# Moving the rank-count matmuls of the MoE router to an earlier slot, one trip later, in the TensorE loop of the output-projection phase

A Trainium2 kernel in raw Bass, reviewed for correctness before it was run.

## The reference

~~~python
import math
import jax, jax.numpy as jnp
from jax import lax
import numpy as np
D_MODEL = 1024
BATCH = 1
SEQ = 2048
DEPTH = 1
HEAD_DIM = 64
DIFF_HEADS = 4
DIFF_V_DIM = 2 * HEAD_DIM
SWA_Q_HEADS = 8
SWA_KV_HEADS = 2
SWA_GROUP = SWA_Q_HEADS // SWA_KV_HEADS
WINDOW = 128
Q_BLOCK = 128
ROPE_THETA = 10000.0
N_GROUPS = 4
EXPERTS_PER_GROUP = 8
N_EXPERTS = N_GROUPS * EXPERTS_PER_GROUP
TOP_K_IN_GROUP = 2
EXPERT_FF = 512
EXPERT_BLOCK = 256
EPS = 1e-6
NEG = -1e30
DIFF_QK_COLS = DIFF_HEADS * 2 * HEAD_DIM
DIFF_V_COLS = DIFF_HEADS * DIFF_V_DIM
SWA_Q_COLS = SWA_Q_HEADS * HEAD_DIM
SWA_KV_COLS = SWA_KV_HEADS * HEAD_DIM
IN_COLS = 2 * DIFF_QK_COLS + DIFF_V_COLS + SWA_Q_COLS + 2 * SWA_KV_COLS
MIX_WIDTH = DIFF_V_COLS + SWA_Q_COLS
SPLITS = [DIFF_QK_COLS, 2 * DIFF_QK_COLS, 2 * DIFF_QK_COLS + DIFF_V_COLS,
          2 * DIFF_QK_COLS + DIFF_V_COLS + SWA_Q_COLS,
          2 * DIFF_QK_COLS + DIFF_V_COLS + SWA_Q_COLS + SWA_KV_COLS]
kernel_name = "hymba_diffattn_swasink_hiermoe"
def rms_norm(x, g):
    xf = x.astype(jnp.float32)
    y = xf * lax.rsqrt(jnp.mean(xf * xf, axis=-1, keepdims=True) + EPS)
    return (y * g.astype(jnp.float32)).astype(x.dtype)
def rope_tables(seq):
    inv = 1.0 / (ROPE_THETA ** (jnp.arange(0, HEAD_DIM, 2, dtype=jnp.float32) / HEAD_DIM))
    ang = jnp.arange(seq, dtype=jnp.float32)[:, None] * inv[None, :]
    return jnp.cos(ang), jnp.sin(ang)
def apply_rope(x, cos, sin):
    half = x.shape[-1] // 2
    shape = (1, x.shape[1]) + (1,) * (x.ndim - 3) + (half,)
    c = cos.reshape(shape).astype(x.dtype)
    s = sin.reshape(shape).astype(x.dtype)
    x1, x2 = x[..., :half], x[..., half:]
    return jnp.concatenate([x1 * c - x2 * s, x1 * s + x2 * c], axis=-1)
def diff_attention(q, k, v, lam, subln_g, lambda_init):
    B, S = q.shape[0], q.shape[1]
    nq = S // Q_BLOCK
    scale = HEAD_DIM ** -0.5
    qb = q.reshape(B, nq, Q_BLOCK, DIFF_HEADS, 2, HEAD_DIM).transpose(1, 0, 2, 3, 4, 5)
    kpos = jnp.arange(S)
    def block(args):
        qblk, i = args
        s = jnp.einsum('bqhcd,bkhcd->bhcqk', qblk, k).astype(jnp.float32) * scale
        qpos = i * Q_BLOCK + jnp.arange(Q_BLOCK)
        causal = kpos[None, :] <= qpos[:, None]
        p = jax.nn.softmax(jnp.where(causal, s, NEG), axis=-1)
        a = p[:, :, 0] - lam * p[:, :, 1]
        return jnp.einsum('bhqk,bkhd->bqhd', a.astype(v.dtype), v)
    o = lax.map(block, (qb, jnp.arange(nq)))
    o = o.transpose(1, 0, 2, 3, 4).reshape(B, S, DIFF_HEADS, DIFF_V_DIM)
    o = rms_norm(o, subln_g) * (1.0 - lambda_init)
    return o.reshape(B, S, DIFF_V_COLS)
def swa_sink_attention(q, k, v, sinks):
    B, S = q.shape[0], q.shape[1]
    nb = S // WINDOW
    scale = HEAD_DIM ** -0.5
    qb = q.reshape(B, nb, WINDOW, SWA_KV_HEADS, SWA_GROUP, HEAD_DIM)
    def with_prev(t):
        t = t.reshape(B, nb, WINDOW, SWA_KV_HEADS, HEAD_DIM)
        prev = jnp.concatenate([jnp.zeros_like(t[:, :1]), t[:, :-1]], axis=1)
        return jnp.concatenate([prev, t], axis=2)
    kw, vw = with_prev(k), with_prev(v)
    s = jnp.einsum('bnqkgd,bnjkd->bnkgqj', qb, kw).astype(jnp.float32) * scale
    qi = jnp.arange(WINDOW)[:, None]
    kj = jnp.arange(2 * WINDOW)[None, :]
    rel = qi + WINDOW - kj
    band = (rel >= 0) & (rel < WINDOW)
    blk = jnp.arange(nb)[:, None, None]
    valid = band[None] & ((blk * WINDOW + kj[None] - WINDOW) >= 0)
    s = jnp.where(valid[None, :, None, None], s, NEG)
    sink = jnp.broadcast_to(
        sinks.astype(jnp.float32).reshape(SWA_KV_HEADS, SWA_GROUP)[None, None, :, :, None, None],
        s.shape[:-1] + (1,))
    p = jax.nn.softmax(jnp.concatenate([s, sink], axis=-1), axis=-1)[..., :-1]
    o = jnp.einsum('bnkgqj,bnjkd->bnqkgd', p.astype(v.dtype), vw)
    return o.reshape(B, S, SWA_Q_COLS)
def hier_moe(xn, w_rg, b_rg, w_re, b_re, w_gate, w_up, w_down):
    B, S, D = xn.shape
    T = B * S
    xt = xn.reshape(T, D)
    pg = jax.nn.softmax((xt @ w_rg).astype(jnp.float32) + b_rg.astype(jnp.float32), axis=-1)
    p_top, g_idx = lax.top_k(pg, 1)
    el = ((xt @ w_re).astype(jnp.float32) + b_re.astype(jnp.float32)).reshape(T, N_GROUPS, EXPERTS_PER_GROUP)
    el_sel = jnp.take_along_axis(el, g_idx[:, :, None], axis=1)[:, 0]
    v2, i2 = lax.top_k(el_sel, TOP_K_IN_GROUP)
    gates = jax.nn.softmax(v2, axis=-1) * p_top
    expert_id = (g_idx * EXPERTS_PER_GROUP + i2).astype(jnp.int32)
    A = T * TOP_K_IN_GROUP
    NB = -(-A // EXPERT_BLOCK) + N_EXPERTS
    P = NB * EXPERT_BLOCK
    e_flat = expert_id.reshape(A)
    g_flat = gates.reshape(A)
    tok_flat = jnp.arange(A, dtype=jnp.int32) // TOP_K_IN_GROUP
    order = jnp.argsort(e_flat)
    e_s, g_s, tok_s = e_flat[order], g_flat[order], tok_flat[order]
    counts = jnp.bincount(e_flat, length=N_EXPERTS).astype(jnp.int32)
    start = jnp.cumsum(counts) - counts
    padded = ((counts + EXPERT_BLOCK - 1) // EXPERT_BLOCK) * EXPERT_BLOCK
    pad_end = jnp.cumsum(padded)
    pad_start = pad_end - padded
    dest = pad_start[e_s] + (jnp.arange(A, dtype=jnp.int32) - start[e_s])
    slot_tok = jnp.full((P,), T, jnp.int32).at[dest].set(tok_s)
    slot_gate = jnp.zeros((P,), jnp.float32).at[dest].set(g_s)
    block_start = jnp.arange(NB, dtype=jnp.int32) * EXPERT_BLOCK
    block_expert = jnp.minimum(jnp.searchsorted(pad_end, block_start, side='right'),
                               N_EXPERTS - 1).astype(jnp.int32)
    x_pad = jnp.concatenate([xt, jnp.zeros((1, D), xt.dtype)], axis=0)
    xs = x_pad[slot_tok].reshape(NB, EXPERT_BLOCK, D)
    def run_block(args):
        xb, e = args
        h = jax.nn.silu(xb @ w_gate[e]) * (xb @ w_up[e])
        return h @ w_down[e]
    ys = lax.map(run_block, (xs, block_expert)).reshape(P, D)
    out = jnp.zeros((T + 1, D), jnp.float32).at[slot_tok].add(ys.astype(jnp.float32) * slot_gate[:, None])[:T]
    return out.reshape(B, S, D).astype(xn.dtype)
def setup_inputs(seed: int = 0) -> dict:
    key = jax.random.key(seed)
    ks = jax.random.split(key, 20)
    f32 = jnp.float32
    L, D = DEPTH, D_MODEL
    nrm = lambda k, shape, s: jax.random.normal(k, shape, f32) * s
    return {
        "x": nrm(ks[0], (BATCH, SEQ, D), 1.0),
        "norm1_g": 1.0 + nrm(ks[1], (L, D), 0.05),
        "w_in": nrm(ks[2], (L, D, IN_COLS), D ** -0.5),
        "lambda_q1": nrm(ks[3], (L, HEAD_DIM), 0.1),
        "lambda_k1": nrm(ks[4], (L, HEAD_DIM), 0.1),
        "lambda_q2": nrm(ks[5], (L, HEAD_DIM), 0.1),
        "lambda_k2": nrm(ks[6], (L, HEAD_DIM), 0.1),
        "subln_g": 1.0 + nrm(ks[7], (L, DIFF_V_DIM), 0.05),
        "sinks": nrm(ks[8], (L, SWA_Q_HEADS), 0.5),
        "w_out": nrm(ks[9], (L, MIX_WIDTH, D), MIX_WIDTH ** -0.5),
        "norm2_g": 1.0 + nrm(ks[10], (L, D), 0.05),
        "w_router_group": nrm(ks[11], (L, D, N_GROUPS), D ** -0.5),
        "b_router_group": nrm(ks[12], (L, N_GROUPS), 0.01),
        "w_router_expert": nrm(ks[13], (L, D, N_EXPERTS), D ** -0.5),
        "b_router_expert": nrm(ks[14], (L, N_EXPERTS), 0.01),
        "w_gate": nrm(ks[15], (L, N_EXPERTS, D, EXPERT_FF), D ** -0.5),
        "w_up": nrm(ks[16], (L, N_EXPERTS, D, EXPERT_FF), D ** -0.5),
        "w_down": nrm(ks[17], (L, N_EXPERTS, EXPERT_FF, D), EXPERT_FF ** -0.5),
        "final_g": 1.0 + nrm(ks[18], (D,), 0.05),
    }
def reference(x, norm1_g, w_in, lambda_q1, lambda_k1, lambda_q2, lambda_k2, subln_g, sinks,
              w_out, norm2_g, w_router_group, b_router_group, w_router_expert, b_router_expert,
              w_gate, w_up, w_down, final_g):
    B, S, D = x.shape
    cos, sin = rope_tables(S)
    for l in range(DEPTH):
        lambda_init = 0.8 - 0.6 * math.exp(-0.3 * l)
        n1 = rms_norm(x, norm1_g[l])
        qkv = n1 @ w_in[l]
        dq, dk, dv, sq, sk, sv = jnp.split(qkv, SPLITS, axis=-1)
        dq = apply_rope(dq.reshape(B, S, DIFF_HEADS, 2, HEAD_DIM), cos, sin)
        dk = apply_rope(dk.reshape(B, S, DIFF_HEADS, 2, HEAD_DIM), cos, sin)
        dv = dv.reshape(B, S, DIFF_HEADS, DIFF_V_DIM)
        lam = (jnp.exp(jnp.sum(lambda_q1[l].astype(jnp.float32) * lambda_k1[l].astype(jnp.float32)))
               - jnp.exp(jnp.sum(lambda_q2[l].astype(jnp.float32) * lambda_k2[l].astype(jnp.float32)))
               + lambda_init)
        o_diff = diff_attention(dq, dk, dv, lam, subln_g[l], lambda_init)
        sq = apply_rope(sq.reshape(B, S, SWA_Q_HEADS, HEAD_DIM), cos, sin)
        sk = apply_rope(sk.reshape(B, S, SWA_KV_HEADS, HEAD_DIM), cos, sin)
        sv = sv.reshape(B, S, SWA_KV_HEADS, HEAD_DIM)
        o_swa = swa_sink_attention(sq, sk, sv, sinks[l])
        x = x + jnp.concatenate([o_diff, o_swa], axis=-1) @ w_out[l]
        n2 = rms_norm(x, norm2_g[l])
        x = x + hier_moe(n2, w_router_group[l], b_router_group[l], w_router_expert[l],
                         b_router_expert[l], w_gate[l], w_up[l], w_down[l])
    return rms_norm(x, final_g)
_drawn_inputs = setup_inputs
def setup_inputs(seed=0):
    import zlib
    import numpy as np
    out = dict(_drawn_inputs(seed))
    spreads = {}
    factors = {'lambda_q2': 200.0,
     'sinks': 25.583,
     'b_router_group': 3.837,
     'b_router_expert': 3.902,
     'lambda_q1': 2.896}
    for name, (base, spread) in spreads.items():
        noise = np.random.default_rng([zlib.crc32(name.encode()), seed]).standard_normal(out[name].shape)
        drawn = base * np.exp(spread * noise) if base else spread * noise
        out[name] = __import__('jax').numpy.asarray(drawn.astype(out[name].dtype))
    for name, factor in factors.items():
        out[name] = (out[name] * factor).astype(out[name].dtype)
    return out
~~~

## The kernel before

This version passed the check below.

Parts that the change does not touch are left out, as marked.

~~~python
import math
from contextlib import ExitStack
import numpy as np
import concourse.bass as bass
from concourse import mybir
F32 = mybir.dt.float32
F32R = mybir.dt.float32r
BF16 = mybir.dt.bfloat16
I32 = mybir.dt.int32
ALU = mybir.AluOpType
ACT = mybir.ActivationFunctionType
AX = mybir.AxisListType
P = 128
D = 1024
KD = D // P
SEQ = 2048
TILES = SEQ // P
HD = 64
DIFF_HEADS = 4
SWA_HEADS = 8
KV_HEADS = 2
IN_COLS = 2304
ROPE_HEADS = 26
QK_BLOCKS = ROPE_HEADS // 2
V_COLS = 640
EPS = 1e-6
NEG = -1e30
# ... lines 28 to 46 left out
def projection(nc, sem, x, norm1_g, w_in, rope, ident_d, ident, power, passed, qk_d, v_d):
    with ExitStack() as ctx:
        def sb(name, shape, dt=F32):
            return ctx.enter_context(nc.sbuf_tensor(name, shape, dt))
        def ps(name, shape):
            return ctx.enter_context(nc.psum_tensor(name, shape, F32))
# ... lines 53 to 76 left out
        RAWS = len(raw)
        PIECE = P
        W_PIECES = IN_COLS // PIECE
# ... lines 80 to 104 left out
        GROUPS = [(0, 512, 0, 8, 0, 0), (512, 512, 8, 8, 2, 1), (1024, 512, None, 0, 0, 2),
                  (1536, 512, 16, 8, 0, 3), (2048, 256, 24, 2, 2, 1)]
        BATCH = [(0, 4), (4, 4), (8, 4), (12, 1)]
        with nc.Block() as block:
# ... lines 109 to 205 left out
            def _(dve):
# ... lines 207 to 224 left out
                def tile(t, s):
# ... lines 226 to 230 left out
                    LOWS = ((4, 7), (7, 11), (11, 16), (16, W_PIECES), (W_PIECES, W_PIECES))
# ... lines 232 to 338 left out
WO_PARTS = 4
WO_SPLITS = KD * WO_PARTS
def attention(nc, sem, qk_d, v_d, lambdas, sinks, ident, passed, masks_d, o_d, mix_d, acc_d, n2_d, slots_d, empty_d,
              w_out, wo_hi, wo_lo, wo_raw, wo_split):
    LAG = 6
    RING = 7
    BUFS = 3
    KEEP = 4
    CHUNK = 512
    DV = 2 * HD
    CHUNKS = SEQ // CHUNK
    PAIRS_SWA = SWA_HEADS // 2
    Q0, K0, V0 = 2 * DIFF_HEADS, 2 * DIFF_HEADS + PAIRS_SWA, DIFF_HEADS * DV
    DIFF_ORDER = [(h, i) for h in range(DIFF_HEADS - 1) for i in range(TILES)]
    DIFF_ORDER += [(DIFF_HEADS - 1, i) for i in range(1, TILES)] + [(DIFF_HEADS - 1, 0)]
    WORK = sum(i + 1 for _, i in DIFF_ORDER)
# ... lines 355 to 361 left out
    STEPS = []
# ... lines 363 to 370 left out
    N = len(STEPS)
    ROWS = len(ORDER)
    DIFF = [n for n in range(N) if STEPS[n][0] == "diff"]
    NEEDS = {min(n for n in DIFF if STEPS[n][1] == h and STEPS[n][2] * P // CHUNK >= c): (h, c)
             for h in range(DIFF_HEADS) for c in range(CHUNKS)}
    FIRST = {m: min(n for n in range(N) if STEPS[n][5] == m) for m in range(ROWS)}
    LAST = {m: max(n for n in range(N) if STEPS[n][5] == m) for m in range(ROWS)}
    ENDS = {n: m for m, n in LAST.items()}
    STATS = [7 if ORDER[m][0] == "window" else 6 if LAST[m] > FIRST[m] else 1 for m in range(ROWS)]
    STAT_END = [sum(STATS[:m + 1]) for m in range(ROWS)]
    LONG = [m for m in range(ROWS) if LAST[m] > FIRST[m]]
    PLACE = [sum(ORDER[k][0] == ORDER[m][0] for k in range(m)) for m in range(ROWS)]
    POOLED = set()
    COMBINED = [sum(n in DIFF and n not in POOLED for n in range(u + 1)) for u in range(N)]
    HALVED = [sum(n in POOLED for n in range(u + 1)) for u in range(N)]
    SLOTS = N + LAG + 4
    LAMBDA_INIT = 0.8 - 0.6 * math.exp(-0.3 * 0)
    LAMBDA_AT = 3
    assert RING > LAG > LAMBDA_AT + 1
    with ExitStack() as ctx:
        def sb(name, shape, dt=F32):
            return ctx.enter_context(nc.sbuf_tensor(name, shape, dt))
        def ps(name, shape):
            return ctx.enter_context(nc.psum_tensor(name, shape, F32))
# ... lines 395 to 435 left out
        LOAD = 5 * 16
        swa_in = [sem("p2_swa_in0"), sem("p2_swa_in1")]
        SWA_LOAD = 7 * 16
# ... lines 439 to 460 left out
        with nc.Block() as block:
# ... lines 462 to 523 left out
            def _(act):
# ... lines 525 to 535 left out
                for n in range(SLOTS):
                    if ENDS.get(n - 1) in LONG:
                        m = ENDS[n - 1]
                        a, b = FIRST[m], LAST[m] + 1
                        act.wait_ge(stat_step, STAT_END[m] - 4)
                        if ORDER[m][0] == "window":
# ... lines 542 to 559 left out
                    if n - LAG - 1 in ENDS:
                        m = ENDS[n - LAG - 1]
                        act.wait_ge(pv_done, LAST[m] + 3)
                        if ORDER[m][0] == "window":
                            t = ORDER[m][2]
# ... lines 565 to 602 left out
            def _(dve):
# ... lines 604 to 622 left out
                def row_maximum(m):
                    a, b, end = FIRST[m], LAST[m] + 1, STAT_END[m]
                    dve.wait_ge(max_ready, b)
                    if ORDER[m][0] == "window":
# ... lines 627 to 637 left out
                def row_scale(m):
                    a, b, end = FIRST[m], LAST[m] + 1, STAT_END[m]
                    if m in LONG:
                        dve.wait_ge(fac_ready, LONG.index(m) + 1)
# ... lines 642 to 684 left out
            def _(pe):
# ... lines 686 to 726 left out
                def times_v(u):
# ... lines 728 to 739 left out
                    else:
                        for b in range(w // P):
                            mm = pe.matmul(o_ps[:, 0:DV], aT[:, u % 2, b * P:(b + 1) * P], v[:, h % 2, j // P + b, :],
                                           start=(u == FIRST[m] and b == 0), stop=(u == LAST[m] and b == w // P - 1))
                    mm.then_inc(pv_done, 1)
                for pair in range(0, SLOTS, 2):
# ... lines 746 to 753 left out
N_GROUPS = 4
N_EXPERTS = 32
PER_GROUP = N_EXPERTS // N_GROUPS
LOGITS = N_GROUPS + N_EXPERTS
SLOT_BLOCKS = SEQ // P
LISTED = N_EXPERTS * SLOT_BLOCKS
def output_projection(nc, sem, x, o_d, mix_d, wo_hi, wo_lo, wo_raw, wo_split, subln_g, norm2_g, w_rg, b_rg, w_re, b_re,
                      ident, power, tables_d, n2_d, acc_d, slots_d, starts, ends, w_d, wg, wu,
                      hi_ready, lo_ready, next_raw, raw_in):
    LAMBDA_INIT = 0.8 - 0.6 * math.exp(-0.3 * 0)
    DV = 2 * HD
    DK = DIFF_HEADS
    G, E = N_GROUPS, N_EXPERTS
    PAD = 8
    TOPK = 2
    EARLY = 8
    LAST = TILES - 1
    with ExitStack() as ctx:
        def sb(name, shape, dt=F32):
            return ctx.enter_context(nc.sbuf_tensor(name, shape, dt))
        def ps(name, shape):
            return ctx.enter_context(nc.psum_tensor(name, shape, F32))
# ... lines 776 to 834 left out
        oT_ps = ps("oT_ps", [P, DK, P])
        lg_ps = [small_ps[:, 0:LOGITS]] * LAST + [proj[:, 0, 0, 0:LOGITS]]
        rank_ps = [small_ps[:, 64:64 + E]] * LAST + [proj[:, 1, 0, 0:E]]
        spare = proj[:, 0, 1, 0:P]
        count_ps = proj[0:E, 1, 1, 0:1]
# ... lines 840 to 875 left out
        CONSTS = 16 * 5
        CHOOSE = 12
        PLACE = 12
        PLACED = TILES * PLACE
        with nc.Block() as block:
            @block.vector
            def _(dve):
# ... lines 883 to 952 left out
                def place(t, s):
                    base = t * PLACE
                    dve.wait_ge(counted, t + 1)
                    if t < LAST:
                        dve.tensor_tensor(before[:, 1 - s, :], before[:, s, :], both[:, s, :], ALU.add)
                    dve.tensor_tensor(prod[:, :, :], hot[:, s, :, :],
# ... lines 959 to 992 left out
                    dve.wait_ge(place_step, PLACED + 2)
                    dve.tensor_scalar(nb[0:E, :], nb_i[0:E, :], 1.0, None, ALU.max).then_inc(place_step, 1)
                    dve.wait_ge(counted, TILES + 2)
                    dve.tensor_copy(start_row[:, :], start_ps).then_inc(place_step, 1)
                    dve.wait_ge(place_step, PLACED + 4)
                    dve.tensor_copy(starts[0:1, :], start_row[:, :]).then_inc(place_step, 1)
                    dve.tensor_scalar(end_row[:, :], start_row[:, 1:], -1.0, None, ALU.add).then_inc(place_step, 1)
                    dve.wait_ge(place_step, PLACED + 6)
                    dve.tensor_copy(ends[0:1, :], end_row[:, :])
                low_swa(0, 0)
                dve.wait_ge(early_in, 16)
                dve.tensor_scalar(go[:, :], go_bc[:, :], 1.0 - LAMBDA_INIT, None, ALU.mult).then_inc(go_ready, 1)
                dve.wait_ge(go_ready, 1)
                sub_norm(0, 0)
                low_o(0, 0)
                sub_norm(1, 1)
                low_swa(1, 1)
                for t in range(TILES):
                    s = t % 2
                    residual(t, s)
                    if t < LAST:
                        low_o(t + 1, 1 - s)
                    if t == 0:
                        dve.wait_ge(table_in, 32)
                        dve.tensor_copy(tri[:, :], tri_f[:, :])
                        dve.memset(ones[:, :], 1.0)
                        dve.memset(before[:, :, :], 0.0)
                        dve.memset(lg[:, :, G:PAD], -3.0 * MAX_TOK)
                        dve.tensor_copy(tok_i[:, :], consts[:, 2, 0:TILES]).then_inc(tables_ready, 1)
                        dve.wait_ge(tables_ready, 1)
                        dve.wait_ge(const_in, CONSTS)
                    dve.wait_ge(h_ready, t + 1)
                    normalize(t, s)
                    if t + 2 < TILES:
                        sub_norm(t + 2, s)
                        low_swa(t + 2, s)
                    if 1 <= t <= EARLY:
                        low_w(t - 1)
                    if t >= 1:
                        choose(t - 1, 1 - s)
                    if t >= 2:
                        place(t - 2, s)
                place(LAST - 1, 1 - LAST % 2)
                choose(LAST, LAST % 2)
                place(LAST, LAST % 2)
                block_table()
            @block.scalar
            def _(act):
                def square_o(t, s):
                    act.wait_ge(tile_in[s], 32 * (t // 2 + 1))
                    if t >= 1:
                        act.wait_ge(oss_ready, DK * t)
                    if t >= 2:
                        act.wait_ge(onorm_ready, t - 1)
                    for hd in range(DK):
                        act.activation(osq[:, hd, :], o_raw[:, s, hd, :], ACT.Square, scale=1.0 / math.sqrt(DV),
                                       accum_out=oss[:, s, hd:hd + 1]).then_inc(oss_ready, 1)
                def high_swa(t, s):
                    if t == 0:
                        act.wait_ge(tile_in[s], 32)
                    if t >= 2:
                        act.wait_ge(proj_ready, t - 1)
                    act.copy(mixT_hi[:, s, DK:, :], swaT[:, s, :, :]).then_inc(swa_high, 1)
                def high_o(t, s):
                    act.wait_ge(o_turned, t + 1)
                    act.copy(mixT_hi[:, s, 0:DK, :], oT_ps[:, :, :]).then_inc(o_high, 1)
                def high_w(k):
                    act.wait_ge(early_raw[k % 2], 16 * (k // 2 + 1))
                    raw = wo_raw[:, k % 2, :].rearrange("p (a b) -> p a b", a=(2, 4, 1)[k // 4])
                    act.copy(piece((wg[0], wu[0]), k), raw).then_inc(hi_ready, 1)
                def turned_n2(t, s):
                    act.wait_ge(n2_turned, t + 1)
                    act.copy(n2T[:, s, :, :], n2t_ps[:, :, :]).then_inc(n2T_ready, 1)
                def gate_exps(t, s):
                    act.wait_ge(choose_step, t * CHOOSE + 8)
                    if t >= 2:
                        act.wait_ge(place_step, (t - 1) * PLACE)
                    if t >= 1:
                        act.wait_ge(gate_exp, 2 * t)
                    act.activation(gexp[:, :], lg[:, s, 0:G], ACT.Exp, bias=ngmax[:, s:s + 1],
                                   accum_out=gsum[:, s:s + 1]).then_inc(gate_exp, 1)
                    act.activation(vexp[:, s:s + 1], top[:, s, 0:1], ACT.Exp, bias=top[:, s, 1:2], scale=-1.0)\
                        .then_inc(gate_exp, 1)
                high_swa(0, 0)
                square_o(0, 0)
                square_o(1, 1)
                high_swa(1, 1)
                high_o(0, 0)
                for t in range(TILES):
                    s = t % 2
                    if t >= 1:
                        turned_n2(t - 1, 1 - s)
                    if t < LAST:
                        high_o(t + 1, 1 - s)
                    act.wait_ge(h_ready, t + 1)
                    if t >= 2:
                        act.wait_ge(n2_ready, t - 1)
                    if t >= 1:
                        act.wait_ge(ss_ready, t)
                    act.activation(sq[:, :], h[:, s, :], ACT.Square, scale=1.0 / math.sqrt(D),
                                   accum_out=ss[:, s:s + 1]).then_inc(ss_ready, 1)
                    if t + 2 < TILES:
                        square_o(t + 2, s)
                        high_swa(t + 2, s)
                    if t < EARLY:
                        high_w(t)
                    if t >= 2:
                        gate_exps(t - 2, s)
                turned_n2(LAST, LAST % 2)
                gate_exps(LAST - 1, 1 - LAST % 2)
                gate_exps(LAST, LAST % 2)
            @block.gpsimd
            def _(pool):
                def sub_root(t, s):
                    pool.wait_ge(oss_ready, t * DK + DK)
                    pool.tensor_tensor(ovar[:, s, :], oss[:, s, :], power[:, 1:2].to_broadcast([P, DK]), ALU.add)\
                        .then_inc(ovar_ready, 1)
                    pool.wait_ge(ovar_ready, t + 1)
                    pool.tensor_tensor(orstd[:, s, :], ovar[:, s, :], power[:, 0:1].to_broadcast([P, DK]), ALU.pow)\
                        .then_inc(orstd_ready, 1)
                def scatter(t):
                    pool.wait_ge(place_step, (t + 1) * PLACE)
                    pool.wait_ge(placed, 1)
                    for k in range(TOPK):
                        pool.indirect_dma_start(slots_d, bass.IndirectOffsetOnAxis(ap=dest[:, t, k:k + 1], axis=0),
                                                pair[:, t, k, :], None).then_inc(scattered, 16)
                sub_root(0, 0)
                sub_root(1, 1)
                pool.wait_ge(tables_ready, 1)
                for k in range(TOPK):
                    ins = pool.tensor_copy(pair[:, :, k, 0].bitcast(I32), tok_i[:, :])
                ins.then_inc(placed, 1)
                for t in range(TILES):
                    s = t % 2
                    pool.wait_ge(ss_ready, t + 1)
                    pool.tensor_tensor(var[:, s:s + 1], ss[:, s:s + 1], power[:, 1:2], ALU.add).then_inc(var_ready, 1)
                    pool.wait_ge(var_ready, t + 1)
                    pool.tensor_tensor(rstd[:, s:s + 1], var[:, s:s + 1], power[:, 0:1], ALU.pow)\
                        .then_inc(rstd_ready, 1)
                    if t + 2 < TILES:
                        sub_root(t + 2, s)
                    if t >= 3:
                        scatter(t - 3)
                for t in range(LAST - 2, TILES):
                    scatter(t)
                pool.wait_ge(scattered, 16 * TOPK * TILES)
                pool.sem_inc(placed, 1)
            @block.tensor
            def _(pe):
                def project(t, s, ks):
                    if ks[0] == 0:
                        pe.wait_ge(o_split, t + 1)
                    else:
                        pe.wait_ge(swa_split, t + 1)
                        if t == 0:
                            pe.wait_ge(wo_split, WO_SPLITS)
                        if t >= 2:
                            pe.wait_ge(h_ready, t - 1)
                    for k in ks:
                        for half in range(2):
                            cols = slice(half * 512, (half + 1) * 512)
                            mm = split_product(pe, proj[:, s, half, :], mixT_hi[:, s, k, :], mixT_lo[:, s, k, :],
                                               wo_hi[:, k, cols], wo_lo[:, k, cols], k == DK, k == DK - 1)
                    if ks[0] == 0:
                        mm.then_inc(proj_ready, 1)
                def turn_o(t, s):
                    pe.wait_ge(onorm_ready, t + 1)
                    if t >= 1:
                        pe.wait_ge(o_split, t)
                    for hd in range(DK):
                        mm = pe.transpose(oT_ps[:, hd, :], onorm[:, s, hd, :], ident[:, :])
                    mm.then_inc(o_turned, 1)
                def turn(t, s):
                    pe.wait_ge(n2_ready, t + 1)
                    if t >= 1:
                        pe.wait_ge(n2T_ready, t)
                    for k in range(KD):
                        mm = pe.transpose(n2t_ps[:, k, :], n2[:, s, k * P:(k + 1) * P], ident[:, :])
                    mm.then_inc(n2_turned, 1)
                def route(t, s):
                    pe.wait_ge(n2T_ready, t + 1)
                    for k in range(KD):
                        mm = pe.matmul(lg_ps[t], n2T[:, s, k, :], wr_sb[:, k, :], start=(k == 0), stop=(k == KD - 1))
                    mm.then_inc(lg_ready, 1)
                def count(t, s):
                    pe.wait_ge(choose_step, (t + 1) * CHOOSE)
                    if t >= 1:
                        pe.wait_ge(place_step, (t - 1) * PLACE + 1)
                    pe.matmul(rank_ps[t], tri[:, :], both[:, s, :], start=True, stop=False)
                    pe.matmul(rank_ps[t], ones[:, :], before[:, s, :], start=False, stop=True).then_inc(counted, 1)
                spin(pe, oT_ps[:, 0, :], ident[:, :], 20)
                for t in range(TILES):
                    s = t % 2
                    project(t, s, range(DK, KD))
                    if t == 0:
                        turn_o(0, 0)
                    if t == 1:
                        pe.wait_ge(const_in, CONSTS)
                    if t == 2:
                        pe.wait_ge(tables_ready, 1)
                    if t >= 1:
                        turn(t - 1, 1 - s)
                    project(t, s, range(DK))
                    if t < LAST:
                        turn_o(t + 1, 1 - s)
                    if t >= 2:
                        count(t - 2, s)
                    if t >= 1:
                        route(t - 1, 1 - s)
                spin(pe, spare, ident[:, :], 20)
                turn(LAST, LAST % 2)
                spin(pe, spare, ident[:, :], 8)
                count(LAST - 1, 1 - LAST % 2)
                route(LAST, LAST % 2)
                count(LAST, LAST % 2)
                for last, a in ((False, before), (True, both)):
                    mm = pe.matmul(count_ps, a[:, LAST % 2, :], ones[:, 0:1], start=not last, stop=last)
                mm.then_inc(counted, 1)
                pe.wait_ge(place_step, PLACED + 3)
                pe.matmul(start_ps, nb[0:E, :], tri[0:E, 0:E + 1], start=True, stop=True).then_inc(counted, 1)
            raw = next_raw()
            @block.sync
            def _(sp):
                def load(t, s):
                    sp.dma_start(swaT[:, s, :, :], mix_d[:, :, t * P:(t + 1) * P].rearrange("b p t -> p b t"))\
                        .then_inc(tile_in[s], 16)
                    sp.dma_start(o_raw[:, s, :, :].rearrange("p h d -> p (h d)"), o_d[t * P:(t + 1) * P, :])\
                        .then_inc(tile_in[s], 16)
                def load_x(t, s):
                    sp.dma_start(h[:, s, :], x[t * P:(t + 1) * P, :]).then_inc(x_in[s], 16)
                sp.dma_start(go_bc[:, :], row_broadcast(subln_g, DV)).then_inc(early_in, 16)
                load(0, 0)
                load_x(0, 0)
                load(1, 1)
                load_x(1, 1)
                sp.dma_start(g_bc[:, :], row_broadcast(norm2_g, D)).then_inc(const_in, 16)
                sp.dma_start(wr_sb[:, :, 0:N_GROUPS], w_rg.rearrange("(k p) n -> p k n", p=P)).then_inc(const_in, 16)
                sp.dma_start(wr_sb[:, :, N_GROUPS:], w_re.rearrange("(k p) n -> p k n", p=P)).then_inc(const_in, 16)
                sp.dma_start(br_sb[:, 0:N_GROUPS], row_broadcast(b_rg, N_GROUPS)).then_inc(const_in, 16)
                sp.dma_start(br_sb[:, N_GROUPS:], row_broadcast(b_re, N_EXPERTS)).then_inc(const_in, 16)
                sp.dma_start(tri_f[:, :], tables_d[0, :, :]).then_inc(table_in, 16)
                sp.dma_start(consts[:, :, :], tables_d[1, :, 0:3 * E].rearrange("p (a e) -> p a e", a=3))\
                    .then_inc(table_in, 16)
                def load_w(k):
                    if k >= 2:
                        sp.wait_ge(lo_ready, k - 1)
                    else:
                        sp.wait_ge(wo_split, WO_SPLITS)
                    sp.dma_start(wo_raw[:, k % 2, :].rearrange("p (a b) -> p a b", a=(2, 4, 1)[k // 4]),
                                 source_piece(w_d, 0, k)).then_inc(early_raw[k % 2], 16)
                for t in range(TILES):
                    s = t % 2
                    if t == LAST:
                        sp.wait_ge(proj_ready, TILES)
                        for e, j in FIRST_LOADS:
                            load_pair(sp, w_d, raw, raw_in, e, j)
                    sp.wait_ge(h_ready, t + 1)
                    sp.dma_start(acc_d[t * P:(t + 1) * P, :], h[:, s, :]).then_inc(h_stored[s], 16)
                    if t + 2 < TILES:
                        load(t + 2, s)
                    if t < EARLY:
                        load_w(t)
                    sp.wait_ge(n2_ready, t + 1)
                    sp.dma_start(n2_d[t * P:(t + 1) * P, :], n2[:, s, :]).then_inc(stored[s], 16)
                    if t + 2 < TILES:
                        sp.wait_ge(h_stored[s], 16 * (t // 2 + 1))
                        load_x(t + 2, s)
                for s in range(2):
                    sp.wait_ge(stored[s], 8 * TILES)
                    sp.wait_ge(h_stored[s], 8 * TILES)
MAX_TOK = 1e30
BLOCKS = 64
FF = 512
KF = FF // P
PIECES = 12
PW = 1024
PAIRS = PIECES // 2
EARLY_PIECES = 8
HALF = FF // 2
def piece(w, k):
    if k < 4:
        return w[0][:, 2 * k:2 * k + 2, :]
    if k < 8:
        half, rows = (k - 4) // 2, (k - 4) % 2
        return w[1][:, 4 * rows:4 * rows + 4, half * HALF:(half + 1) * HALF]
    return w[2][:, k - 8:k - 7, :]
def source_piece(w_d, e, k):
    return piece([w[bass.ds(e, 1), :, :].rearrange("o (k p) n -> p (o k) n", p=P) for w in w_d], k)
def source_pair(w_d, e, j):
    gate, up, down = [w[bass.ds(e, 1), :, :].rearrange("o (k p) n -> p (o k) n", p=P) for w in w_d]
    if j < 2:
        return gate[:, 4 * j:4 * j + 4, :]
    if j < 4:
        return up[:, :, (j - 2) * HALF:(j - 1) * HALF]
    return down[:, 2 * (j - 4):2 * (j - 4) + 2, :]
def raw_piece(raw, k):
    return raw[:, k, :].rearrange("p (a b) -> p a b", a=(2, 4, 1)[k // 4])
FIRST_LOADS = [(0, j) for j in range(EARLY_PIECES // 2, PAIRS)] + [(1, j) for j in range(EARLY_PIECES // 2)]
def load_pair(eng, w_d, raw, raw_in, e, j):
    eng.dma_start(raw[:, 2 * j:2 * j + 2, :].rearrange("p a b -> p (a b)")
                  .rearrange("p (a b) -> p a b", a=(4, 8, 2)[j // 2]), source_pair(w_d, e, j)).then_inc(raw_in[j], 16)
def experts(nc, sem, n2_d, acc_d, slots_d, empty_d, final_g, power, out, w_gate, w_up, w_down, ident, passed, wg, wu, starts, ends, hi_ready,
            lo_ready, raw, raw_in):
    SIGNALLED = [0, 1, 2, 4, 6, 8, 9, 10]
    W_D = (w_gate, w_up, w_down)
    with ExitStack() as ctx:
        def sb(name, shape, dt=F32):
            return ctx.enter_context(nc.sbuf_tensor(name, shape, dt))
        def ps(name, shape):
            return ctx.enter_context(nc.psum_tensor(name, shape, F32))
        wd = [sb(f"wd_{part}", [P, KF, D], F32R) for part in ("hi", "lo")]
        slots = sb("slots6", [P, LISTED, 3])
        fetch = sb("fetch6", [P, 1], I32)
        own = sb("own6", [P, 3])
        g_bc = sb("gf_bc", [P, D])
        whole = sb("whole6", [P, D])
        sq = sb("sq6", [P, D], BF16)
        ss = sb("ss6", [P, 1])
        var = sb("var6", [P, 1])
        rstd = sb("rstd6", [P, 1])
        final = sb("final6", [P, D])
        whole_at = sb("whole_at6", [P, 1], I32)
        final_at = sb("final_at6", [P, 1], I32)
        x = sb("x6", [P, D])
        xT_hi = sb("xT_hi", [P, KD, P], F32R)
        xT_lo = sb("xT_lo", [P, KD, P], F32R)
        hid = sb("hid", [P, FF])
        hT_hi = sb("hT_hi", [P, KF, P], F32R)
        hT_lo = sb("hT_lo", [P, KF, P], F32R)
        y = sb("y6", [P, D])
        warm = sb("warm6", [P, 1])
        xT_ps = ps("xT_ps", [P, KD, P])
        g_ps = ps("g_ps", [P, FF])
        u_ps = ps("u_ps", [P, 2, FF])
        y_ps = ps("y_ps", [P, 2, 512])
        piece_used = sem("p6_piece_used")
        fetch_ready = sem("p6_fetch_ready")
        own_ready = sem("p6_own_ready")
        x_in = sem("p6_x_in")
        x_turned = sem("p6_x_turned")
        xT_ready = sem("p6_xT_ready")
        xT_split = sem("p6_xT_split")
        g_done = sem("p6_g_done")
        u_done = sem("p6_u_done")
        silu_ready = sem("p6_silu_ready")
        hid_ready = sem("p6_hid_ready")
        h_turned = sem("p6_h_turned")
        hT_ready = sem("p6_hT_ready")
        hT_split = sem("p6_hT_split")
        y_done = sem("p6_y_done")
        y_ready = sem("p6_y_ready")
        own_free = sem("p6_own_free")
        g_in = sem("p6_g_in")
        at_ready = sem("p6_at_ready")
        whole_in = sem("p6_whole_in")
        ss_ready = sem("p6_ss_ready")
        var_ready = sem("p6_var_ready")
        rstd_ready = sem("p6_rstd_ready")
        final_ready = sem("p6_final_ready")
        stored = sem("p6_stored")
        def block_count(eng):
            return eng.value_load(starts[0:1, N_EXPERTS:N_EXPERTS + 1], min_val=1, max_val=BLOCKS)
        def over_experts(eng, one_block):
            def expert(e, replaced):
                first = eng.value_load(starts[0:1, bass.ds(e, 1)], min_val=0, max_val=BLOCKS - 1)
                last = eng.value_load(ends[0:1, bass.ds(e, 1)], min_val=0, max_val=BLOCKS - 1)
                with eng.If(first < last):
                    with eng.Fori(first, last) as b:
                        one_block(b, e, False, e * SLOT_BLOCKS + b - first, e * SLOT_BLOCKS + b + 1 - first)
                one_block(last, e, replaced, e * SLOT_BLOCKS + last - first, (e + 1) * SLOT_BLOCKS if replaced else 0)
            with eng.Fori(0, N_EXPERTS - 1) as e:
                expert(e, True)
            expert(N_EXPERTS - 1, False)
        def hi_there(e, k):
            return hi_ready, e * PIECES + (k + 1)
        def lo_there(e, k):
            return lo_ready, e * PIECES + (k + 1)
        def wait_used(eng, b, e, k):
            if k in SIGNALLED:
                eng.wait_ge(piece_used, e * len(SIGNALLED) + (SIGNALLED.index(k) + 1))
            elif k == 3:
                eng.wait_ge(g_done, b + 1)
            elif k == PIECES - 1:
                eng.wait_ge(y_done, b + 1)
            else:
                eng.wait_ge(u_done, b * 2 + (k - 3) // 2)
        HI = (wg[0], wu[0], wd[0])
        LO = (wg[1], wu[1], wd[1])
        with nc.Block() as block:
            @block.sync
            def _(sp):
                sp.dma_start(g_bc[:, :], row_broadcast(final_g, D)).then_inc(g_in, 16)
                for j in range(EARLY_PIECES // 2, PAIRS):
                    sp.wait_ge(*lo_there(0, 2 * j + 1))
                    load_pair(sp, W_D, raw, raw_in, 1, j)
                with sp.Fori(1, N_EXPERTS - 1) as e:
                    for j in range(PAIRS):
                        sp.wait_ge(*lo_there(e, 2 * j + 1))
                        load_pair(sp, W_D, raw, raw_in, e + 1, j)
            @block.gpsimd
            def _(pool):
                def within(row):
                    return nc.s_assert_within(row, 0, LISTED - 1, skip_runtime_bounds_check_because=
                                              "an expert has at most SEQ tokens, so at most SLOT_BLOCKS blocks")
                def gather(b, row):
                    pool.tensor_copy(fetch[:, :], slots[:, bass.ds(row, 1), 0].bitcast(I32)).then_inc(fetch_ready, 1)
# ... lines 1399 to 1637 left out
def build(nc, x, norm1_g, w_in, lambda_q1, lambda_k1, lambda_q2, lambda_k2, subln_g, sinks, w_out, norm2_g,
          w_router_group, b_router_group, w_router_expert, b_router_expert, w_gate, w_up, w_down, final_g,
          rope, ident, masks, tables, empty, out):
    qk_d = nc.dram_tensor("qk_scratch", [2, QK_BLOCKS, P, SEQ], F32).ap()
    v_d = nc.dram_tensor("v_scratch", [SEQ, V_COLS], F32).ap()
    o_d = nc.dram_tensor("o_scratch", [SEQ, DIFF_HEADS * 2 * HD], F32).ap()
    mix_d = nc.dram_tensor("mix_scratch", [SWA_HEADS // 2, P, SEQ], F32).ap()
    n2_d = nc.dram_tensor("n2_scratch", [SEQ + P, D], F32).ap()
    acc_d = nc.dram_tensor("acc_scratch", [SEQ + P, D], F32).ap()
    slots_d = nc.dram_tensor("slots_scratch", [P * LISTED, 3], F32).ap()
    with ExitStack() as ctx:
        def sb(name, shape, dt=F32):
            return ctx.enter_context(nc.sbuf_tensor(name, shape, dt))
        def sem(name):
            return ctx.enter_context(nc.semaphore(name))
# ... lines 1653 to 1656 left out
        with ExitStack() as held:
            with ExitStack() as wo:
                def right(name, shape, dt=F32):
                    return wo.enter_context(nc.sbuf_tensor(name, shape, dt, side="right"))
                wo_raw = held.enter_context(nc.sbuf_tensor("wo_raw", [P, 2, D], F32, side="right"))
# ... lines 1662 to 1666 left out
                def kept(name, shape, dt=F32):
                    return held.enter_context(nc.sbuf_tensor(name, shape, dt))
# ... lines 1669 to 1675 left out
                def next_raw():
                    wo.close()
                    raw.append(held.enter_context(nc.sbuf_tensor("raw_pieces", [P, PIECES, PW], F32, side="right")))
# ... lines 1679 to 1706 left out
_INS = ["x", "norm1_g", "w_in", "lambda_q1", "lambda_k1", "lambda_q2", "lambda_k2", "subln_g", "sinks", "w_out",
        "norm2_g", "w_router_group", "b_router_group", "w_router_expert", "b_router_expert", "w_gate", "w_up",
        "w_down", "final_g"]
def kernel(**inputs):
# ... lines 1711 to 1714 left out
    def declare(name, a):
        arrays[f"in_{name}"] = a
        args[name] = nc.dram_tensor(f"in_{name}", a.shape, mybir.dt.from_np(a.dtype), kind="ExternalInput").ap()
# ... lines 1718 to 1722 left out
    out = nc.dram_tensor("out_0", [SEQ, D], F32, kind="ExternalOutput").ap()
# ... lines 1724 to 1727 left out
~~~

## The change

In the TensorE stream, the rank matmuls of token tile t-2 came near the end of trip t and waited for the whole `choose` of that tile. The change puts them one trip later, after the SWA half of `project`, as `count(t - 3, 1 - s)`, so that TensorE has projection work to run while VectorE finishes choosing. On the last trip `count(t - 2, s)` stays in its old place. The tail after the loop therefore still begins with tile 14.

~~~diff
--- before.py
+++ after.py
@@ -1189,14 +1189,16 @@
                     if t == 1:
                         pe.wait_ge(const_in, CONSTS)
                     if t == 2:
                         pe.wait_ge(tables_ready, 1)
+                    if t >= 3:
+                        count(t - 3, 1 - s)
                     if t >= 1:
                         turn(t - 1, 1 - s)
                     project(t, s, range(DK))
                     if t < LAST:
                         turn_o(t + 1, 1 - s)
-                    if t >= 2:
+                    if t == LAST:
                         count(t - 2, s)
                     if t >= 1:
                         route(t - 1, 1 - s)
                 spin(pe, spare, ident[:, :], 20)
~~~

## The check

The check is the build for the chip, then a run in the instruction-level simulator with its race detector on. The run must end, and the outputs must be finite and agree with the reference within bounds. The ways it can end:

A. it passes
B. a data race: two accesses to the same memory (SBUF, PSUM or DRAM) that nothing orders, a PSUM bank conflict among them
C. a semaphore race: a wait that different increments can meet, or an increment or clear that is not ordered with a wait and can change what the wait sees
D. deadlock or hang: instructions wait on each other for ever, whether the build finds the cycle, the simulator stops, or the run times out
E. NaN or inf turns up in an output or on the way
F. wrong values: finite, but they differ from the reference by more than the check allows
G. a read of memory that was never written or still holds another tile's data, or an access out of bounds
H. the build refuses the kernel: no space, an operand or instruction that the hardware rules do not allow, or a check of the builder such as low-precision accumulation
I. the chip stops the program with an error

## The review, before the run

**Coverage and parity.** Trips 3 to 15 call `count(0)` to `count(12)`. Trip 15 also calls `count(13)`, and the tail calls 14 and 15. Each tile is counted once and in order, so `counted` still reaches t+1 for tile t. Slot `1 - s` at trip t is the parity of t-3, and `s` at trip 15 is the parity of 13. Both are right.

**Deadlock.** `place(t-2)` in DVE trip t now waits for a count in PE trip t+1.
- Before that count, PE needs `swa_split >= t+2` (`low_swa(t+1)`, DVE trip t-1) and `h_ready >= t`.
- The count needs `choose(t-2)` and the first step of `place(t-3)`, both in DVE trip t-1.
- The rest of PE trip t needs only `low_o(t)`, `normalize(t-1)` and `sub_norm(t+1)` from DVE trip t-1, plus ACT work that does not wait for `place(t-2)`.
- At the end, DVE trip 14 waits for `count(12)` early in PE trip 15. `count(13)` then finds `choose(13)` and `place(12)` satisfiable.

No cycle is found.

**`before`, `both`.** `place(t)` writes `before[:, 1 - s, :]` after `counted >= t+1`, and `count(t+1)` waits for `place_step >= t*PLACE + 1`. `choose(t+2)` may reuse `both[:, s]` because `place(t)` precedes it on DVE and has waited for `count(t)`. Both are safe.

**`rank_ps` against the next count.** The wait on `place_step` is unchanged, so this is safe if the first `place` step is the reader, as before.

**`small_ps`: `lg_ps` and `rank_ps`.** This deserves the least trust. `lg_ps = [small_ps[:, 0:LOGITS]] * LAST` gives tiles 0 to 14 one buffer, and `rank_ps` sits in the same PSUM tensor. `route(t)` overwrites the logits with only `pe.wait_ge(n2T_ready, t + 1)`. It has no wait of its own on the reader of the previous logits. That reader is VectorE's `choose`; its body is not shown, but no ACT or Pool code in this phase reads `lg_ps`.

Before the change, `count(t-2)` stood directly ahead of `route(t-1)` and waited for `choose_step >= (t-1)*CHOOSE`. That protected the old logits through PE program order. The edge is now gone for trips 2 to 14.

Trip 2 in numbers:
- `route(1)` waits for `n2T_ready >= 2`, from `turned_n2(1)`, from `turn(1)`, from `n2_ready >= 2`, which is `normalize(1)` in DVE trip 1.
- `turn_o(3)` ahead of it waits for `onorm_ready >= 4`, which is `sub_norm(3)` in DVE trip 1.
- In that DVE trip `choose(0)` comes after `normalize(1)`, `sub_norm(3)`, `low_swa(3)` and `low_w(0)`.
- No count runs on PE before trip 3.

So `choose(0)` reading `lg_ps[0]` and `route(1)` writing the same bytes have no order. ACT gives none: before `turned_n2(1)` it has run no `gate_exps`. In later trips it has only run `gate_exps(t-3)`, which waits for `choose(t-3)`, while the reader at risk is `choose(t-2)`. The new `count(t-3)` also proves only `choose(t-3)`.

Two weaker conflicts sit in the same tensor. `count(t-3)` writes ranks while `choose(t-2)` may read logits. `route(t-1)` may write logits while `place(t-3)` reads ranks. The old order closed both, because `choose(t-1)` waited for `route(t-1)` before `place(t-2)`, and the next count waited for that place. The Trainium skill's PSUM page says such accesses must be guarded by bank and quadrant, not by address.

**Timing and numerics.** The matmuls of `project(t, s, range(DK))` stand between `turn(t-1)` and `route(t-1)`, so `choose` would usually read first and the values would probably be right. That is luck of timing, not a semaphore edge, and a race detector looks for the edge. Accumulation flags and operands are unchanged.

**Tail.** `count(13)` still precedes `route(14)` and waits for `choose(13)`. Tile 15 uses `proj` banks as before.

Chances: A 9%, B 84%, C 2%, D 2%, E 0%, F 2%, G 1%, H 0%, I 0%.
Forecast: B

## The result

The version failed with a data race.

~~~text
PsumBankConflict: PSUM bank conflict (core 0): PE WRITE(small_ps) and the earlier DVE READ(small_ps) both use PSUM bank 6, partitions 0-31, and nothing orders them: the earlier instruction is DVE instruction #1232 and engine PE is only synchronized with DVE instructions through #1228. Two engines may not access one 2048-byte PSUM bank within the same 32-partition quadrant at the same time, reads included and whether or not their bytes overlap (here partitions 0-127 on DVE and 0-127 on PE): the bank is one single-ported RAM per partition and the hardware does not arbitrate. On trn2 the NEFF runs to completion and NRT reports TRAINIUM_NC_ERROR_TYPE_PSUM_COLLISION (NRT_EXEC_COMPLETED_WITH_ERR, code 1004), a colliding read can return corrupted data and a colliding Activation or DVE write is mostly dropped; measured for every pairing of a PE write, an Activation read or write and a DVE read or write in one block, clean across quadrants and across banks. Order the two with a semaphore wait, or put them on different banks. (neuron-cc's scheduler fences such pairs, in a pass concourse does not run; Tile serializes the accesses to each PSUM bank.)
Prior Instruction I-11612 : DVE TensorTensor out=[dt.float32@lg5_set+8:[[80, 128], [1, 32]]] in=[dt.float32@small_ps_set+4:[[512, 128], [1, 32]], dt.float32@b_router_sb_set+4:[[36, 128], [1, 32]]] op=AluOpType.add  update:S[p4_lg_taken]++1
Current Instruction I-13471 :  PE Matmult wait:S[p4_n2T_ready]>=2 out=[dt.float32@small_ps_set:[[512, 128], [1, 36]]] in=[dt.float32@w_router_sb_set:[[288, 128], [1, 36]], dt.float32@n2T_set+1024:[[2048, 128], [1, 128]]] start_tensor_calc=True stop_tensor_calc=False tile_size=(128, 128) tile_position=(0, 0) 
~~~

## The repair

A later version passed the same check. Against the failing version:

~~~diff
--- before.py
+++ after.py
@@ -1136,71 +1136,78 @@
                 for t in range(LAST - 2, TILES):
                     scatter(t)
                 pool.wait_ge(scattered, 16 * TOPK * TILES)
                 pool.sem_inc(placed, 1)
             @block.tensor
             def _(pe):
                 def project(t, s, ks):
                     if ks[0] == 0:
                         pe.wait_ge(o_split, t + 1)
-                    else:
+                    elif ks[0] == DK:
                         pe.wait_ge(swa_split, t + 1)
                         if t == 0:
                             pe.wait_ge(wo_split, WO_SPLITS)
                         if t >= 2:
                             pe.wait_ge(h_ready, t - 1)
                     for k in ks:
                         for half in range(2):
                             cols = slice(half * 512, (half + 1) * 512)
                             mm = split_product(pe, proj[:, s, half, :], mixT_hi[:, s, k, :], mixT_lo[:, s, k, :],
                                                wo_hi[:, k, cols], wo_lo[:, k, cols], k == DK, k == DK - 1)
-                    if ks[0] == 0:
+                    if ks[-1] == DK - 1:
                         mm.then_inc(proj_ready, 1)
                 def turn_o(t, s):
                     pe.wait_ge(onorm_ready, t + 1)
                     if t >= 1:
                         pe.wait_ge(o_split, t)
                     for hd in range(DK):
                         mm = pe.transpose(oT_ps[:, hd, :], onorm[:, s, hd, :], ident[:, :])
                     mm.then_inc(o_turned, 1)
                 def turn(t, s):
                     pe.wait_ge(n2_ready, t + 1)
                     if t >= 1:
                         pe.wait_ge(n2T_ready, t)
                     for k in range(KD):
                         mm = pe.transpose(n2t_ps[:, k, :], n2[:, s, k * P:(k + 1) * P], ident[:, :])
                     mm.then_inc(n2_turned, 1)
                 def route(t, s):
                     pe.wait_ge(n2T_ready, t + 1)
+                    if 1 <= t < LAST:
+                        pe.wait_ge(lg_taken, t)
+                    if 2 <= t < LAST:
+                        pe.wait_ge(place_step, (t - 2) * PLACE + 1)
                     for k in range(KD):
                         mm = pe.matmul(lg_ps[t], n2T[:, s, k, :], wr_sb[:, k, :], start=(k == 0), stop=(k == KD - 1))
                     mm.then_inc(lg_ready, 1)
                 def count(t, s):
                     pe.wait_ge(choose_step, (t + 1) * CHOOSE)
+                    if t < LAST - 2:
+                        pe.wait_ge(lg_taken, t + 2)
                     if t >= 1:
                         pe.wait_ge(place_step, (t - 1) * PLACE + 1)
                     pe.matmul(rank_ps[t], tri[:, :], both[:, s, :], start=True, stop=False)
                     pe.matmul(rank_ps[t], ones[:, :], before[:, s, :], start=False, stop=True).then_inc(counted, 1)
                 spin(pe, oT_ps[:, 0, :], ident[:, :], 20)
                 for t in range(TILES):
                     s = t % 2
                     project(t, s, range(DK, KD))
                     if t == 0:
                         turn_o(0, 0)
                     if t == 1:
                         pe.wait_ge(const_in, CONSTS)
                     if t == 2:
                         pe.wait_ge(tables_ready, 1)
+                    if t >= 1:
+                        turn(t - 1, 1 - s)
+                    project(t, s, range(DK // 2))
                     if t >= 3:
                         count(t - 3, 1 - s)
-                    if t >= 1:
-                        turn(t - 1, 1 - s)
-                    project(t, s, range(DK))
+                    project(t, s, range(DK // 2, DK))
                     if t < LAST:
                         turn_o(t + 1, 1 - s)
                     if t == LAST:
                         count(t - 2, s)
                     if t >= 1:
                         route(t - 1, 1 - s)
                 spin(pe, spare, ident[:, :], 20)
                 turn(LAST, LAST % 2)
                 spin(pe, spare, ident[:, :], 8)
~~~

## Which parts matter

Each of these was run through the same check:

- the repair without its part at lines 1145 to 1145 (from `else:`) of the failing version: passed the check
- the repair without its part at lines 1193 to 1197 (from `if t >= 3:`) of the failing version: passed the check
- only the part of the repair at lines 1174 to 1174 (from `for k in range(KD):`) of the failing version: failed with a data race ("PsumBankConflict: PSUM bank conflict (core 0): DVE READ(small_ps) and the earlier PE WRITE(small_ps) both use PSUM bank 6, partitions 0-31, and nothing orders them: the earlier instruction is PE instruction #5810 and engine DVE is only synchronized with PE instructions through #5784. Two engines may not access one 2048-byte PSUM bank within the same 32-partition quadrant at the same time, reads included and whether or not their bytes overlap (here partitions 0-127 on PE and 0-127 on DVE): the bank is one single-ported RAM per partition and the hardware d")
- the repair without its part at lines 1179 to 1179 (from `if t >= 1:`) of the failing version: failed with a data race ("PsumBankConflict: PSUM bank conflict (core 0): DVE READ(small_ps) and the earlier PE WRITE(small_ps) both use PSUM bank 6, partitions 0-31, and nothing orders them: the earlier instruction is PE instruction #5830 and engine DVE is only synchronized with PE instructions through #5784. Two engines may not access one 2048-byte PSUM bank within the same 32-partition quadrant at the same time, reads included and whether or not their bytes overlap (here partitions 0-127 on PE and 0-127 on DVE): the bank is one single-ported RAM per partition and the hardware d")
- only the part of the repair at lines 1145 to 1145 (from `else:`) of the failing version: failed with a data race, as before
- only the part of the repair at lines 1156 to 1156 (from `if ks[0] == 0:`) of the failing version: failed with a data race, as before

## Why

**The fault.** Tiles 0 to 14 share one logits buffer, `lg_ps = [small_ps[:, 0:LOGITS]] * LAST`, and their ranks sit in the same tensor at `small_ps[:, 64:64 + E]`. In the failing version `route(t)` waits only on `pe.wait_ge(n2T_ready, t + 1)`. That shows its own input is ready, not that VectorE has read the previous logits.

Before the change, `count(t - 2, s)` stood just ahead of `route(t - 1, 1 - s)`. Its `pe.wait_ge(choose_step, (t + 1) * CHOOSE)` meant that `choose(t - 2)` had finished. PE program order carried this edge to `route`. The change left that call only on trip 15 and put `count(t - 3, 1 - s)` higher up.

**The reported pair.** The writer waits for `S[p4_n2T_ready]>=2`, so it is `route(1)`, in PE trip 2, before any count. It writes 36 columns. The reader adds the router bias to 32 columns from offset 4, so the bytes overlap. Only `route(0)` has produced logits by then, so the reader is `choose(0)`, in DVE trip 1.

In that DVE trip, after `residual(1)` and `low_o(2)`, come `normalize(1)` and `sub_norm(3)`, then `low_swa(3)`, `low_w(0)` and `choose(0)`. PE's latest proof of DVE progress is `turn_o(3)`, waiting for `sub_norm(3)`. This fits "only synchronized with DVE instructions through #1228" against a reader at #1232, though the bodies of those helpers are left out.

**The second pair.** With only the `route` part of the repair, this report is gone and another appears: a DVE read of `small_ps` after an unordered PE write. The writer fits the moved `count(t - 3)`, which waits for `choose(t - 3)` and, from the second count on, a step of `place(t - 4)`, while `choose(t - 2)` may still read logits. The two use different columns but the same bank.

The repair without the wait in `count` fails in the same way. The PE writer moves from #5810 to #5830, while DVE's known point stays at #5784. Twenty instructions equal the eight transposes of `turn` plus four `split_product` calls of three matmuls each. That is what the repair places ahead of the count, if `split_product` issues three; its body is left out.

**What cures it.**
- In `route`, `pe.wait_ge(lg_taken, t)` waits for the increment attached to the read of tile t-1. This is the missing edge of the report.
- In `route`, `pe.wait_ge(place_step, (t - 2) * PLACE + 1)` orders the write after the rank read of `place(t - 2)`, if that read is the helper's first counted step; its body is printed only in part. That read comes after `choose(t - 1)` on DVE, so `lg_taken` does not cover it.
- In `count`, `pe.wait_ge(lg_taken, t + 2)` covers tiles 0 to t+1, whose last logits `route(t + 1)` wrote in the previous trip. The run without it fails.

These wait for the readers, so they cure the fault and do not merely quiet the checker. At the end, `count(13)` follows `count(12)` with no route between, and `count(14)` waits for `choose(14)`. Neither needs the new wait.

**What has no part in it.** The repair passes without the move of the count between two halves of `project`, so the early position is no fault once the waits are there. It passes without `elif ks[0] == DK:`. The `ks[-1] == DK - 1` test keeps the `proj_ready` increment on the tile's last matmul when `project` is split; the old test would put it after the first half. With unsplit calls it selects the same case. Alone, neither of those two condition edits changes the failure. The waits in `route` and `count` on their own, without the other three parts, were not run together, but should behave like the run that left out the split.

**Not settled.** No run isolates the two waits inside `route`, and no run drops only the `route` part. The trip of the second conflict is not shown.

## On a chip

Yes, if the two accesses meet in time: the Trainium skill's PSUM page says such a meeting in one bank and quadrant ends with status 1004 and can give the reader wrong data, and here `route(1)` also overwrites the very logits being read. The projection matmuls ahead of `route` may often let VectorE read first, but no hardware run is shown.

## The review in hindsight

The review was right, and named the exact pair before the run. The deciding step was to ask what `route` had relied on: "It has no wait of its own on the reader of the previous logits", and then "That protected the old logits through PE program order." Its count for trip 2, with `turn_o(3)` proving only `sub_norm(3)` while `choose(0)` comes later on DVE, matches the small gap between #1228 and #1232 in the tool's message.

One real flaw is the ranking of what it called "Two weaker conflicts". The first of them, `count(t-3)` writing ranks while `choose(t-2)` reads logits, fails the check by itself, as far as the message shows: the repair without the `lg_taken` wait in `count` still fails. The shared tensor in `lg_ps` and `rank_ps`, with the review's own remark that access is guarded by bank and quadrant, already put it on a level with the main conflict. The other, `route` against the rank read of `place`, is covered in the repair by the `place_step` wait, but no run isolates it.

## What to carry to other kernels

Before moving a block of instructions that begins with a wait, list what later instructions on the same engine got from that wait by program order, and give them waits of their own. For each PSUM write, find each read or write of any column of that bank by another engine and the edge that orders it, since disjoint columns in the same quadrant still conflict. When a repair gives one writer its edge, check every other writer of the bank too: here the waits in `route` alone left `count` racing.
